# A change to a kernel

A Trainium2 kernel in Tile for eight cores. Each change is traced through the code before it is run; then its result is given, and at the end why.

## The inputs

From the reference program:

~~~python
D_MODEL = 2048
BATCH = 1
SEQ = 256
DEPTH = 2
CHUNK = 64
N_META = 16
N_MIXERS = 2
N_S5_LAYERS = (DEPTH + 1) // 2
N_ATT_LAYERS = DEPTH // 2
EPS = 1e-6
S5_WIDTH = D_MODEL // 2
S5_GROUP = 16
S5_GROUPS = S5_WIDTH // S5_GROUP
S5_STATE = 64
DT_MIN = 1e-3
DT_MAX = 1e-1
HEAD_DIM = 64
N_HEADS = D_MODEL // HEAD_DIM
N_KV = N_HEADS // 8
GQA = N_HEADS // N_KV
Q_WIDTH = N_HEADS * HEAD_DIM
KV_WIDTH = N_KV * HEAD_DIM
WINDOW = 128
WINDOW_CHUNKS = WINDOW // CHUNK
REL_BUCKETS = 32
REL_MAX_DIST = 128
D_FF = 4 * D_MODEL
kernel_name = "hybrid_s5_swa_sink_streaming_trunk"
~~~

The reference program's inputs, by name, type and shape, before any split over the cores:

~~~text
x: bfloat16 [1, 256, 2048]
meta_tokens: bfloat16 [16, 2048]
norm_mix_gain: bfloat16 [2, 2048]
norm_mlp_gain: bfloat16 [2, 2048]
s5_w_in: bfloat16 [1, 2048, 1024]
s5_log_dt: bfloat16 [1, 64]
s5_a_re: bfloat16 [1, 64, 64]
s5_a_im: bfloat16 [1, 64, 64]
s5_b_re: bfloat16 [1, 64, 64, 16]
s5_b_im: bfloat16 [1, 64, 64, 16]
s5_c_re: bfloat16 [1, 64, 16, 64]
s5_c_im: bfloat16 [1, 64, 16, 64]
s5_d: bfloat16 [1, 1024]
s5_w_glu: bfloat16 [1, 1024, 1024]
s5_b_glu: bfloat16 [1, 1024]
s5_w_out: bfloat16 [1, 1024, 2048]
attn_w_qkv: bfloat16 [1, 2048, 2560]
attn_q_gain: bfloat16 [1, 64]
attn_k_gain: bfloat16 [1, 64]
attn_sinks: bfloat16 [1, 32]
attn_w_o: bfloat16 [1, 2048, 2048]
rel_bias_table: bfloat16 [32, 32]
mlp_w1: bfloat16 [2, 2048, 8192]
mlp_w2: bfloat16 [2, 8192, 2048]
~~~

## The kernel

This version passes the check below. Parts that the changes do not touch are left out, as marked.

~~~python
import math
import numpy as np
import concourse.bass as bass
from concourse import mybir
BF = mybir.dt.bfloat16
F16 = mybir.dt.float16
F32 = mybir.dt.float32
ACT = mybir.ActivationFunctionType
ALU = mybir.AluOpType
AX = mybir.AxisListType
ALL = ("core_a", "core_b", "hbm")
GROUPS = [list(range(8))]
EPS = 1e-6
S0 = 2.0 ** -4
S1 = 2.0 ** -6
S2 = 2.0 ** -6
MASK = -1.0e30
W = 512
RUNS = [(-280, -91, 15), (-90, -64, 14), (-63, -46, 13), (-45, -32, 12), (-31, -23, 11), (-22, -16, 10), (-15, -12, 9),
        (-11, -8, 8), (-7, -7, 7), (-6, -6, 6), (-5, -5, 5), (-4, -4, 4), (-3, -3, 3), (-2, -2, 2), (-1, -1, 1), (0, 0, 0),
        (1, 1, 17), (2, 2, 18), (3, 3, 19), (4, 4, 20), (5, 5, 21), (6, 6, 22), (7, 7, 23), (8, 11, 24), (12, 15, 25),
        (16, 22, 26), (23, 31, 27), (32, 45, 28), (46, 63, 29), (64, 90, 30), (91, 231, 31)]
# ... lines 23 to 43 left out
def kernel(tc, ins, outs):
    nc = tc.nc
    out = outs[0]
    SYNC = mybir.DependencyInfo(mybir.DependencyClass.Sync, mybir.DependencyReason.DATA)
# ... lines 48 to 52 left out
    HALF = [dict(i=0, off=0, n=144, m0=16), dict(i=1, off=144, n=128, m0=0)]
    from contextlib import ExitStack
    es = ExitStack()
    with es:
        P = es.enter_context(tc.sbuf_pool(name="persist", bufs=1))
        PSM = es.enter_context(tc.psum_pool(name="psm", bufs=3))
        PSA = es.enter_context(tc.psum_pool(name="psa", bufs=5))
        def mm(shape, dt=F32, name="mm"):
            return PSM.tile(shape, dt, tag="mm", name=name)
        def pa(shape, dt=F32, name="pa"):
            return PSA.tile(shape, dt, tag="pa", name=name)
        Ar = [P.tile([128, 4, 8 * 2 * h["n"]], F16, name=f"Ar{h['i']}") for h in HALF]
# ... lines 65 to 68 left out
        EX = [4, 2]
        H1r = [P.tile([128, 8, 2 * h["n"] + EX[h["i"]]], F16, name=f"H1r{h['i']}") for h in HALF]
        H2r = [P.tile([128, 8, 2 * h["n"] + EX[h["i"]]], F16, name=f"H2r{h['i']}") for h in HALF]
        H3r = [H2r[i][:].rearrange("p r f -> p (r f)").bitcast(BF)[:, 0:8 * 258].rearrange("p (r f) -> p r f", r=8) for i in range(2)]
        Or = [H1r[i][:].rearrange("p r f -> p (r f)")[:, 0:2048].rearrange("p (r f) -> p r f", r=8) for i in range(2)]
        DP = es.enter_context(tc.tile_pool(name="dramp", bufs=1, space=bass.MemoryType.DRAM))
        OUTr = [H1r[i][:].rearrange("p r f -> p (r f)").bitcast(BF)[:, 0:2048].rearrange("p (r f) -> p r f", r=8) for i in range(2)]
        Tdr = DP.tile([4, W], BF, name="Tdr")
# ... lines 77 to 79 left out
        def bcast(dst, src, pat, rearr=False):
            s = cc.sems[sem_i[0]]
            sem_i[0] += 1
            inc = cc.remote_dma_broadcast_einops(dst, src, remote_sem=s, **({"rearrange": pat} if rearr else {"repeat": pat}))
            cc.wait_inc(s, inc, acquire=[dst])
        ident_b = P.tile([128, 128], BF, name="ident_b")
        ident_f = P.tile([128, 128], F32, name="ident_f")
        ident_h = P.tile([128, 128], F16, name="ident_h")
        ones_b = P.tile([128, 128], BF, name="ones_b")
        flip_b = P.tile([128, 128], BF, name="flip_b")
        ones_f = P.tile([128, 128], F32, name="ones_f")
        I32 = mybir.dt.int32
        tmp_rs = P.tile([128, 2, 8], F32, name="tmp_rs")
        def rsqrt_steps(y, x, shape, iters=2, tmp=None):
            p, n = shape
            t = (tmp if tmp is not None else tmp_rs[:, 0, :])[0:p, 0:n]
            out_ = [lambda: nc.vector.tensor_scalar(out=t.bitcast(I32), in0=x.bitcast(I32), scalar1=1, scalar2=None, op0=ALU.logical_shift_right),
                    lambda: nc.vector.tensor_scalar(out=y.bitcast(I32), in0=t.bitcast(I32), scalar1=-1.0, scalar2=float(0x5F3759DF), op0=ALU.mult, op1=ALU.add)]
            for _ in range(iters):
                out_ += [lambda: nc.vector.tensor_mul(t, y, y),
                         lambda: nc.vector.scalar_tensor_tensor(out=t, in0=t, scalar=-0.5, in1=x, op0=ALU.mult, op1=ALU.mult),
                         lambda: nc.vector.scalar_tensor_tensor(out=y, in0=t, scalar=1.5, in1=y, op0=ALU.add, op1=ALU.mult)]
            return out_
        def rsqrt(*a, **k):
            for f in rsqrt_steps(*a, **k):
                f()
        def weave(small, big):
            n = max(len(small), len(big))
            for q in range(n):
                for lst in (small, big):
                    for f in lst[q * len(lst) // n:(q + 1) * len(lst) // n]:
                        f()
        w1t = [P.tile([128, 16, 256], BF, name=f"w1_{j}") for j in range(4)]
        w2t = [P.tile([128, 16, 256], BF, name=f"w2_{j}") for j in range(4)]
        hT1 = P.tile([128, 2, 272], F32, name="hT1")
        hT2 = P.tile([128, 2, 272], F32, name="hT2")
        bias = P.tile([128, 4, 288], BF, name="bias")
        sink = P.tile([128, 4], F32, name="sink")
        nsink = P.tile([128, 4], F32, name="nsink")
        gml = P.tile([128, 2, 2], F32, name="gml")
        gmx = P.tile([128, 2], F32, name="gmx")
        qkg = P.tile([128, 1], F32, name="qkg")
# ... lines 122 to 124 left out
        def wload(dst, src, lag=4):
            ins_ = nc.sync.dma_start(out=dst, in_=src)
            if gate[0] is not None:
                tc.add_manual_dep(ins_.ins, gate[0].ins.name, SYNC, reason="gate")
            dma_log.append(ins_)
            if len(dma_log) > lag:
                tc.add_manual_dep(ins_.ins, dma_log[-lag - 1].ins.name, SYNC, reason="pace")
            return ins_
        SP5 = tc.sbuf_pool(name="s5pool", bufs=1)
        S = SP5.__enter__()
        V = nc.vector
        ET = mybir.EngineType
        MAN = {ET.PE, ET.DVE, ET.Activation, ET.Pool}
        ms_front = tc.manual_schedule(engines=MAN)
        ms_front.__enter__()
        MAGIC = 12582912.0
        TWO_PI = 6.283185
        NT = 145
        par_b = S.tile([128, 3, 4], BF, name="par_b")
        xm = S.tile([16, 2048], BF, name="xm", tag="tXM")
        xt = [S.tile([128, 2048], BF, name=f"xt{j}", tag=f"tX{j}") for j in range(2)]
        xm2 = S.tile([128, 256], BF, name="xm2")
        win_b = S.tile([128, 16, 128], BF, name="win_b", tag="tWB")
        gk = S.tile([128, 16], BF, name="gk")
        Bn = S.tile([128, 2, 4, 16], BF, name="Bn")
        cn = S.tile([128, 2, 2, 64], BF, name="cn")
        dcol = S.tile([128, 2], BF, name="dcol")
        xsl = [S.tile([128, 256], BF, name=f"xsl{j}") for j in range(2)]
        xsm = S.tile([16, 256], BF, name="xsm")
# ... lines 154 to 178 left out
        def load_mlp_w1(l, tiles, js, nq=2, lag=4):
            m = 16 // nq
            for t, j in zip(tiles, js):
                for q in range(nq):
                    wload(t[:, m * q:m * q + m, :], w1v[l][:, m * q:m * q + m, 256 * j:256 * j + 256], lag)
        def load_mlp_w2(l, tiles, js, nq=2, lag=4):
            m = 8 // nq
            for t, j in zip(tiles, js):
                tv = t[:].rearrange("p (r e) n -> p r e n", e=2)
                for q in range(nq):
                    for e in range(2):
                        wload(tv[:, m * q:m * q + m, e, :], w2v[l, j, :, m * q:m * q + m, e, :], lag)
        gtmp = P.tile([128, 6], BF, name="gtmp")
        qkt = P.tile([128, 2], BF, name="qkt")
        sinkb = P.tile([128, 4], BF, name="sinkb")
        tabb = S.tile([32, 4], BF, name="tabb")
        oneh = S.tile([32, W], BF, name="oneh")
        qkf = P.tile([128, 2], F32, name="qkf")
# ... lines 197 to 212 left out
        hpi = S.tile([128, 1], F32, name="hpi")
        V.memset(hpi[:], math.pi / 2.0)
        stx = S.tile([128, 3], F32, name="stx")
        rx = S.tile([128, 3], F32, name="rx")
        V.memset(stx[:, 2:3], 2048.0)
        nhalf = S.tile([128, 3], F32, name="nhalf")
        V.memset(nhalf[:], -0.5)
        junk = S.tile([128, 2048], BF, name="junk", tag="tsq")
        warm = S.tile([128, 2], F32, name="warm")
        nc.scalar.activation(out=warm[:, 0:1], in_=hpi[:], func=ACT.Exp)
        nc.gpsimd.memset(ident_f[:], 0.0)
        nc.gpsimd.affine_select(out=ident_f[:], in_=ident_f[:], compare_op=ALU.not_equal, fill=1.0, base=0, pattern=[[-1, 128]], channel_multiplier=1)
        nc.gpsimd.dma_start(out=gk[:], in_=ins["norm_mix_gain"][0].rearrange("(p k) -> p k", k=16))
        iot = S.tile([128, NT], F32, name="iot")
        nc.gpsimd.iota(iot[:], pattern=[[1, NT]], base=0, channel_multiplier=0, allow_small_or_imprecise_dtypes=True)
        Bd = S.tile([128, 2, 4 * 160], BF, name="Bd")
        nc.gpsimd.memset(Bd[:], 0.0)
        grp = S.tile([128, 16], F32, name="grp")
        nc.gpsimd.memset(grp[:], 1.0)
        nc.gpsimd.affine_select(out=grp[:], in_=grp[:], compare_op=ALU.is_ge, fill=0.0, base=0, pattern=[[-8, 16]], channel_multiplier=1)
        nc.gpsimd.affine_select(out=grp[:], in_=grp[:], compare_op=ALU.is_ge, fill=0.0, base=7, pattern=[[8, 16]], channel_multiplier=-1)
        V.tensor_copy(out=ident_b[:], in_=ident_f[:])
        V.tensor_copy(out=ident_h[:], in_=ident_f[:])
        wps = mm([128, 512], name="warm")
        for j in range(30):
            nc.tensor.matmul(wps[:, 0:128], lhsT=ones_b[:], rhs=ones_b[:], start=True, stop=True)
        G = nc.gpsimd
        gkf = S.tile([128, 16], F32, name="gkf")
        G.tensor_copy(out=gkf[:], in_=gk[:])
        xT, u16, gT, zT = {}, {}, {}, {}
        for h in HALF:
            xT[h["i"]] = S.tile([128, 16, h["n"]], BF, name=f"xT{h['i']}")
        def fill(n):
            fp = mm([128, 128], name="fill")
            for _ in range(n):
                nc.tensor.matmul(fp[:], lhsT=ones_b[:], rhs=ones_b[:], start=True, stop=True)
# ... lines 249 to 255 left out
            def copy():
                if eng:
                    nc.scalar.copy(out=dst, in_=tp[:])
                else:
                    V.tensor_copy(out=dst, in_=tp[:])
# ... lines 261 to 263 left out
        par = S.tile([128, 20, 4], F32, name="par")
        ARE, AIM, LDT, DT, LRE, LIM, MAG, TH, K_, FR, SN, CS, BRE, BIM, DEN, FRE, FIM, T1, T2, AB = [par[:, j, :] for j in range(20)]
        xx = S.tile([128, 4, NT], F32, name="xx", tag="txx")
        kk = S.tile([128, 4, NT], F32, name="kk", tag="tkk")
        ct = S.tile([128, 4, NT], F16, name="ct")
        st_ = S.tile([128, 4, NT], F16, name="st_")
        fch = [
            lambda: V.tensor_scalar(out=K_, in0=TH, scalar1=MAGIC, scalar2=MAGIC, op0=ALU.add, op1=ALU.subtract),
            lambda: V.tensor_mul(T1, ARE, ARE),
            lambda: V.tensor_sub(FR, TH, K_),
# ... lines 274 to 289 left out
        win = S.tile([128, 16, 128], F16, name="win")
        def gain_win(eng, k0, k1):
            eng.tensor_tensor(out=win[:, k0:k1, :], in0=win_b[:, k0:k1, :],
                              in1=gk[:, k0:k1].unsqueeze(2).to_broadcast([128, k1 - k0, 128]), op=ALU.mult)
        def gain_act(k):
            nc.scalar.activation(out=win[:, k, :], in_=win_b[:, k, :], func=ACT.Copy, scale=gkf[:, k:k + 1])
        mcol = S.tile([128, 1], F32, name="mcol")
        xmv = xm[:].rearrange("t (p k) -> t k p", k=16)
        transposes(0, 0, 0)
        transposes(0, 1, 0)
        V.tensor_copy(out=par[:, 0:3, :], in_=par_b[:])
        transposes(0, 2, 0)
        transposes(0, 3, 0)
        nc.scalar.activation(out=DT, in_=LDT, func=ACT.Exp)
        nc.scalar.activation(out=junk[:], in_=xt[0][:], func=ACT.Square, accum_out=stx[:, 0:1])
        tpm = mm([128, 16, 16], BF, name="xtm")
        for k in range(16):
# ... lines 307 to 309 left out
        V.tensor_scalar(out=TH, in0=LIM, scalar1=1.0 / (2.0 * math.pi), scalar2=None, op0=ALU.mult)
        nc.scalar.activation(out=MAG, in_=LRE, func=ACT.Exp)
        V.tensor_tensor(out=xx[:], in0=iot[:].unsqueeze(1).to_broadcast([128, 4, NT]), in1=TH.unsqueeze(2).to_broadcast([128, 4, NT]), op=ALU.mult)
        V.tensor_copy(out=xT[0][:, :, 0:16], in_=tpm[:])
        V.tensor_scalar(out=kk[:], in0=xx[:], scalar1=MAGIC, scalar2=MAGIC, op0=ALU.add, op1=ALU.subtract)
        for a in range(2):
            for ri in range(2):
                G.tensor_copy(out=Bd[64 * a:64 * a + 64, ri, :].rearrange("p (i q) -> p i q", q=160)[:, :, 16 * a:16 * a + 16], in_=Bn[64 * a:64 * a + 64, ri])
        CW = Ar[1][:, 2, 0:1920].rearrange("p (v f) -> p v f", v=3)
        dd = Ar[1][:, 3, 0:128].bitcast(BF)
        G.memset(CW, 0.0)
        BT = S.tile([128, 2, 4, 128], BF, name="BT")
# ... lines 322 to 328 left out
        for k in range(10, 12):
            gain_act(k)
        nc.scalar.activation(out=junk[:, 0:256], in_=xm2[:], func=ACT.Square, accum_out=mcol[:])
        gain_win(G, 0, 3)
        gain_win(G, 3, 6)
# ... lines 334 to 337 left out
        KORD = (6, 7, 8, 9, 0, 1, 2, 10, 11, 12, 13, 14, 15, 3, 4, 5)
        def proj(h, q0=0, q1=16):
            i, n, m0 = h["i"], h["n"], h["m0"]
            if q0 == 0:
                ups[i] = pa([128, n], name="ups")
            for q in range(q0, q1):
                k = KORD[q]
                nc.tensor.matmul(ups[i][:], lhsT=win[:, k, :], rhs=xT[i][:, k, :], start=q == 0, stop=q == 15)
# ... lines 346 to 349 left out
        V.tensor_copy(out=stx[0:16, 2:3], in_=mps[:])
        V.tensor_scalar(out=stx[:, 0:3:2], in0=stx[:, 0:3:2], scalar1=1.0 / 2048.0, scalar2=EPS, op0=ALU.mult, op1=ALU.add)
        G.tensor_tensor(out=rx[:, 0:3:2], in0=stx[:, 0:3:2], in1=nhalf[:, 0:3:2], op=ALU.pow)
        V.tensor_sub(xx[:], xx[:], kk[:])
        dgx = [S.tile([128, h["n"]], F32, name=f"dgx{h['i']}") for h in HALF]
        V.tensor_scalar(out=dgx[0][:, 16:144], in0=ident_f[:], scalar1=rx[:, 0:1], scalar2=None, op0=ALU.mult)
        V.tensor_scalar(out=dgx[0][0:16, 0:16], in0=ident_f[0:16, 0:16], scalar1=rx[0:16, 2:3], scalar2=None, op0=ALU.mult)
        V.tensor_scalar(out=kk[:].bitcast(I32), in0=xx[:].bitcast(I32), scalar1=0x7FFFFFFF, scalar2=None, op0=ALU.bitwise_and)
        for f in fch:
# ... lines 359 to 361 left out
        nc.scalar.activation(out=warm[:, 1:2], in_=hpi[:], func=ACT.Sin)
        nc.scalar.activation(out=ct[:], in_=kk[:], func=ACT.Sin, scale=-TWO_PI, bias=hpi[:])
        nc.scalar.activation(out=st_[:], in_=xx[:], func=ACT.Sin, scale=TWO_PI)
        nc.scalar.activation(out=SN, in_=FR, func=ACT.Sin, scale=TWO_PI)
        nc.scalar.activation(out=CS, in_=AB, func=ACT.Sin, scale=-TWO_PI, bias=hpi[:])
        G.memset(flip_b[:], 0.0)
        G.affine_select(out=flip_b[:], in_=flip_b[:], compare_op=ALU.not_equal, fill=1.0, base=-127, pattern=[[1, 128]], channel_multiplier=1)
        def bcast_rms(h):
            i, n, m0 = h["i"], h["n"], h["m0"]
            rps[i] = pa([128, n], name="rps")
            nc.tensor.matmul(rps[i][:, m0:n], lhsT=ones_f[:], rhs=dgx[i][:, m0:n], start=True, stop=True)
            if m0:
                nc.tensor.matmul(rps[i][:, 0:16], lhsT=ones_f[0:16, :], rhs=dgx[i][0:16, 0:16], start=True, stop=True, skip_group_check=True)
        def scale_u(h):
            i, n = h["i"], h["n"]
            rbc = S.tile([128, n], F32, name=f"rbc{i}")
            V.tensor_copy(out=rbc[:], in_=rps[i][:])
            u16[i] = Ar[1][:, 3, 128:256] if i else S.tile([128, n], F16, name="u0")[:]
            V.tensor_mul(u16[i], ups[i][:], rbc[:])
        b16, mt = {}, {}
        CT = [ct[:, :, 0:h["n"]] for h in HALF]
        ST = [st_[:, :, 0:h["n"]] for h in HALF]
        def drive(h, split):
            i, n = h["i"], h["n"]
            b16[i] = S.tile([128, 2, 4, n], F16, name=f"b16_{i}", tag="b16A" if i == 0 else "b16B")
            for ri in range(2):
                for j in range(2):
                    bps = pa([128, 2, n], name="bps")
                    for q in range(2):
                        nc.tensor.matmul(bps[:, q, :], lhsT=BT[:, ri, 2 * j + q, :], rhs=u16[i], start=True, stop=True)
                    if split and ri == 0:
                        V.tensor_copy(out=b16[i][:, ri, 2 * j:2 * j + 2, :], in_=bps[:])
                    else:
                        nc.scalar.copy(out=b16[i][:, ri, 2 * j:2 * j + 2, :], in_=bps[:])
# ... lines 396 to 400 left out
        mt[0] = S.tile([128, 4, 4, 144], F16, name="mt0", tag="tXM")
        mt[1] = S.tile([128, 4, 4, 128], F16, name="mt1")
        w16 = [S.tile([128, 2, 4, HALF[0]["n"]], F16, name="w16_0", tag="tX0"), None]
        pr = [S.tile([128, 4, 4, HALF[0]["n"]], F16, name="pr0", tag="tWB"), None]
# ... lines 405 to 413 left out
        Cc = S.tile([128, 2, 4, 16], F32, name="Cc")
# ... lines 415 to 420 left out
        df = S.tile([128, 2], F32, name="df")
        G.tensor_copy(out=df[:], in_=dcol[:])
        nc.scalar.activation(out=dd, in_=ident_f[:], func=ACT.Copy, scale=df[:, 0:1])
        fill(50)
        T4 = Ar[1][0:4, 3, 256:256 + W].bitcast(BF)
# ... lines 426 to 434 left out
        Cf = S.tile([128, 6, 4, 16], F32, name="Cf")
        fre_b = FRE.unsqueeze(2).to_broadcast([128, 4, 16])
        fim_b = FIM.unsqueeze(2).to_broadcast([128, 4, 16])
        bgl = P.tile([128, 1], F32, name="bgl")
# ... lines 439 to 444 left out
        for v_, (src, sg) in enumerate(((4, 1.0), (4, -1.0), (5, -1.0))):
            for a in range(2):
                dst = CW[64 * a:64 * a + 64, v_].rearrange("p (i q) -> p i q", q=160)[:, :, 16 * a:16 * a + 16]
                if a:
                    nc.scalar.activation(out=dst, in_=Cf[64 * a:64 * a + 64, src], func=ACT.Copy, scale=sg)
                else:
                    G.tensor_scalar(out=dst, in0=Cf[64 * a:64 * a + 64, src], scalar1=sg, scalar2=None, op0=ALU.mult)
        G.tensor_scalar(out=bgl[:], in0=df[:, 1:2], scalar1=0.5, scalar2=None, op0=ALU.mult)
        nc.scalar.activation(out=junk[:], in_=xt[1][:], func=ACT.Square, accum_out=stx[:, 1:2])
        def scan(i, ri, js, src):
            n = HALF[i]["n"]
            for j in js:
                init = 0.0 if i == 0 else wi[:, ri, j:j + 1]
                V.tensor_tensor_scan(out=w16[i][:, ri, j, :], data0=MAG[:, j:j + 1].to_broadcast([128, n]), data1=src[:, j, :],
                                     initial=init, op0=ALU.mult, op1=ALU.add)
        def emit_y(h):
            i, n = h["i"], h["n"]
# ... lines 462 to 467 left out
                    nc.tensor.matmul(yps[:], lhsT=CW[:, v_, 128 * j:128 * j + 128], rhs=pr[i][:, q, j, :], start=False, stop=(qi == 3 and j == 3))
            gT[i] = P.tile([128, n], F16, tag="gT", bufs=2, name=f"g{i}")
            last = nc.scalar.activation(out=gT[i][:], in_=yps[:], func=ACT.Gelu_apprx_tanh)
            bcast(Gr[i], gT[i][:], "R p f -> S p R f")
            if i == 0:
                gate[0] = last
                wload(w1t[2][:, 12:16, :], w1v[0][:, 12:16, 512:768], 3)
                for q in range(4):
                    wload(w1t[3][:, 4 * q:4 * q + 4, :], w1v[0][:, 4 * q:4 * q + 4, 768:1024], 3)
                gate[0] = None
                load_mlp_w2(0, w2t[0:2], range(2), 2, 3)
                load_mlp_w2(0, w2t[2:4], range(2, 4), 2)
        scan(0, 0, range(4), m1)
        V.tensor_mul(pr[0][:, 0], CT[0], w16[0][:, 0])
        V.tensor_sub(m3, m3, m4)
        G.tensor_mul(pr[0][:, 2], ST[0], w16[0][:, 0])
        scan(0, 1, range(4), m3)
        V.tensor_mul(pr[0][:, 1], ST[0], w16[0][:, 1])
        V.tensor_mul(pr[0][:, 3], CT[0], w16[0][:, 1])
        emit_y(HALF[0])
        xc2()
        xc3()
        w16[1] = S.tile([128, 2, 4, HALF[1]["n"]], F16, name="w16_1", tag="tX1")
        pr[1] = Ar[1][:, 1, :].rearrange("p (q j f) -> p q j f", q=4, j=4)
        V.tensor_scalar(out=stx[:, 1:2], in0=stx[:, 1:2], scalar1=1.0 / 2048.0, scalar2=EPS, op0=ALU.mult, op1=ALU.add)
        G.tensor_tensor(out=rx[:, 1:2], in0=stx[:, 1:2], in1=nhalf[:, 1:2], op=ALU.pow)
        wi = S.tile([128, 2, 4], F32, name="wi")
        wl = S.tile([128, 4, 4], F32, name="wl")
        c144, s144 = ct[:, :, 144], st_[:, :, 144]
        V.tensor_mul(wl[:, 0], w16[0][:, 0, :, 143], c144)
        V.tensor_mul(wl[:, 1], w16[0][:, 1, :, 143], s144)
        V.tensor_mul(wl[:, 2], w16[0][:, 1, :, 143], c144)
        V.tensor_mul(wl[:, 3], w16[0][:, 0, :, 143], s144)
        V.tensor_sub(wi[:, 0], wl[:, 0], wl[:, 1])
        V.tensor_add(wi[:, 1], wl[:, 2], wl[:, 3])
        V.tensor_scalar(out=dgx[1][:], in0=ident_f[:], scalar1=rx[:, 1:2], scalar2=None, op0=ALU.mult)
        V.tensor_scalar(out=gml[:, 0, :], in0=gtmp[:, 0:2], scalar1=S0, scalar2=None, op0=ALU.mult)
        V.tensor_scalar(out=gml[:, 1, :], in0=gtmp[:, 2:4], scalar1=S2, scalar2=None, op0=ALU.mult)
        V.tensor_scalar(out=gmx[:], in0=gtmp[:, 4:6], scalar1=S1, scalar2=None, op0=ALU.mult)
        proj(HALF[1])
        def glu(h):
            i, n = h["i"], h["n"]
            sp = pa([128, n], name="glu")
            for r in range(8):
                nc.tensor.matmul(sp[:], lhsT=wglu[:, r, :], rhs=Gr[i][:, r, :], start=r == 0, stop=r == 7)
            th = P.tile([128, n], F32, tag="th", name=f"th{i}")
            nc.scalar.activation(out=th[:], in_=sp[:], func=ACT.Tanh, scale=0.5, bias=bgl[:])
            zT[i] = P.tile([128, n], F16, tag="zT", bufs=2, name=f"z{i}")
            V.scalar_tensor_tensor(out=zT[i][:], in0=th[:], scalar=1.0, in1=gT[i][:], op0=ALU.add, op1=ALU.mult)
            bcast(Zr[i], zT[i][:], "R p f -> S p R f")
        def residual(h):
            i, off, n, m0 = h["i"], h["off"], h["n"], h["m0"]
            for b in range(2):
                tp = pa([128, n], BF, name="rtp")
                if m0:
                    nc.tensor.transpose(tp[:, 0:16], xsm[:, 128 * b:128 * b + 128], ident_b[0:16, 0:16])
                nc.tensor.transpose(tp[:, m0:n], xsl[i][:, 128 * b:128 * b + 128], ident_b[:])
                nc.scalar.copy(out=hT1[:, b, off:off + n], in_=tp[:])
        hooks = {}
        def at(key, ins_):
            if key in hooks:
                gate[0] = ins_
                hooks.pop(key)()
                gate[0] = None
        def send_h(h, hT, c0, n, m0, dst, gains, dt, tag, pe=0.0):
            i = h["i"]
            ex = 4 if m0 else 2
            pay = P.tile([128, 2 * n + ex], dt, tag=f"pay{i}{dt}", name=f"pay{tag}{i}")
            sq = P.tile([128, 2, n], BF, tag="sqh", name=f"sq{tag}{i}")
            if m0:
                V.memset(pay[:, 2 * n + 2:2 * n + 4], 0.0)
            nc.scalar.activation(out=sq[:, 0], in_=hT[:, 0, c0:c0 + n], func=ACT.Square)
            nc.scalar.activation(out=pay[:, 0:n], in_=hT[:, 0, c0:c0 + n], func=ACT.Copy, scale=gains[:, 0:1])
            nc.vector.tensor_mul(sq[:, 1], hT[:, 1, c0:c0 + n], hT[:, 1, c0:c0 + n])
            nc.vector.tensor_scalar(out=pay[:, n:2 * n], in0=hT[:, 1, c0:c0 + n], scalar1=gains[:, 1:2], scalar2=None, op0=ALU.mult)
            yield pe, 0.3 if tag == "h3" and i == 1 else 0.95
            stp = pa([128, 2], name="stp")
            for b in range(2):
                nc.tensor.matmul(stp[:, 0:1], lhsT=sq[:, b, m0:n], rhs=ones_b[:, 0:1], start=b == 0, stop=b == 1)
            pf = pay[:, 2 * n:2 * n + ex].bitcast(F32)
            if m0:
                for b in range(2):
                    nc.tensor.matmul(stp[0:16, 1:2], lhsT=sq[:, b, 0:16], rhs=ones_b[:, 0:1], start=b == 0, stop=b == 1, skip_group_check=True)
                V.tensor_copy(out=pf[0:16, 1:2], in_=stp[0:16, 1:2])
            last = V.tensor_copy(out=pf[:, 0:1], in_=stp[:, 0:1])
            bcast(dst.rearrange("p r f -> p (r f)").bitcast(I32).rearrange("p (r f) -> p r f", r=8), pay[:].bitcast(I32), "R p f -> S p R f")
            at((tag, i), last)
            if tag == "h3":
                done.add(i)
                if i == 0:
                    turn_h3(h)
            yield 0.1, 3.4
        def mean_sq(h, buf, n, m0, tag):
            i = h["i"]
            ex = 2 if m0 else 1
            ss = Q.tile([128, 2], F32, tag=f"ss{i}", name=f"ss{tag}{i}")
            f = buf.rearrange("p r f -> p (r f)").bitcast(F32).rearrange("p (r f) -> p f r", r=8)
            V.tensor_reduce(out=ss[:, 0:ex], in_=f[:, n:n + ex, :], axis=AX.X, op=ALU.add)
            V.tensor_scalar(out=ss[:, 0:ex], in0=ss[:, 0:ex], scalar1=1.0 / 2048.0, scalar2=EPS, op0=ALU.mult, op1=ALU.add)
            return ss
        def w_out(h):
            i, off, n, m0 = h["i"], h["off"], h["n"], h["m0"]
            for b in range(2):
                op = pa([128, n], name="op")
                for r in range(8):
                    nc.tensor.matmul(op[:], lhsT=wout[:, r, 128 * b:128 * b + 128], rhs=Zr[i][:, r, :], start=r == 0, stop=r == 7)
                V.scalar_tensor_tensor(out=hT1[:, b, off:off + n], in0=op[:], scalar=0.5, in1=hT1[:, b, off:off + n], op0=ALU.mult, op1=ALU.add)
        def send_h1(h):
            return send_h(h, hT1, h["off"], h["n"], h["m0"], H1r[h["i"]][:], gml[:, 0, :], F16, "h1")
        residual(HALF[0])
        bcast_rms(HALF[1])
        scale_u(HALF[1])
        fill(2)
        glu(HALF[0])
        drive(HALF[1], False)
        q1, q2, q3, q4 = [mt[1][:, q] for q in range(4)]
        G.tensor_mul(q3, CT[1], b16[1][:, 1])
        V.tensor_mul(q1, CT[1], b16[1][:, 0])
        V.tensor_mul(q2, ST[1], b16[1][:, 1])
        G.tensor_mul(q4, ST[1], b16[1][:, 0])
        V.tensor_add(q1, q1, q2)
        residual(HALF[1])
        scan(1, 0, (0, 1), q1)
        fill(24)
        w_out(HALF[0])
        sa = send_h1(HALF[0])
        next(sa)
        fill(7)
        next(sa)
        scan(1, 0, (2, 3), q1)
        V.tensor_sub(q3, q3, q4)
        scan(1, 1, range(4), q3)
        fill(40)
        V.tensor_mul(pr[1][:, 0], CT[1], w16[1][:, 0])
        V.tensor_mul(pr[1][:, 2], ST[1], w16[1][:, 0])
        V.tensor_mul(pr[1][:, 1], ST[1], w16[1][:, 1])
        V.tensor_mul(pr[1][:, 3], CT[1], w16[1][:, 1])
        V.tensor_copy(out=qkf[:], in_=qkt[:])
        V.tensor_copy(out=sink[:], in_=sinkb[:])
        V.tensor_scalar(out=nsink[:], in0=sink[:], scalar1=-1.0, scalar2=None, op0=ALU.mult)
        V.tensor_scalar(out=qkg[:], in0=qkf[:, 0:1], scalar1=qkf[:, 1:2], scalar2=0.125, op0=ALU.mult, op1=ALU.mult)
        ms_front.__exit__(None, None, None)
        SP5.__exit__(None, None, None)
        def skew(c, n):
            t = Tdr[:]
            return bass.AP(t.tensor, t.offset + c - 127, [[1, 128], [W, 4], [1, n]])
        L = es.enter_context(tc.sbuf_pool(name="late", bufs=1, reuse_waits="tile"))
        Q = L
        wqkv = L.tile([128, 16, 384], BF, name="wqkv")
        wo = L.tile([128, 16, 256], BF, name="wo")
        w1n = [L.tile([128, 16, 256], BF, name=f"w1n_{j}") for j in range(2)] + w1t[0:2]
        w2n = [L.tile([128, 16, 256], BF, name=f"w2n_{j}") for j in range(2)] + w2t[0:2]
# ... lines 620 to 622 left out
        def load_q(q):
            wload(wqkv[:, 4 * q:4 * q + 4, 0:256], qv[:, 4 * q:4 * q + 4, bass.ds(pid * 256, 256)], 3)
        def load_attn():
            load_q(0)
            load_q(1)
            wload(wqkv[:, :, 256:320], qv[:, :, bass.ds(kvo + 2048, 64)], 3)
            wload(wqkv[:, :, 320:384], qv[:, :, bass.ds(kvo + 2304, 64)], 3)
            load_q(2)
            load_q(3)
        def load_attn2():
            wload(bias[:, :, 0:272], skew(136, 272), 3)
            for q in range(4):
                wload(wo[:, 4 * q:4 * q + 4, :], wov[:, 4 * q:4 * q + 4, :], 3)
            load_mlp_w1(1, w1n[0:2], range(2), 4, 4)
        kTA = [L.tile([128, 144], F16, name=f"kTA{q}") for q in range(2)]
        kTB = [L.tile([128, 208], F16, name=f"kTB{q}") for q in range(2)]
# ... lines 639 to 642 left out
        vA = L.tile([128, 192], F16, name="vA")
        vAm = L.tile([80, 192], F16, name="vAm")
        PtA = L.tile([128, 4, 144], F16, name="PtA")
        PtB = L.tile([128, 4, 208], F16, name="PtB")
        vB = L.tile([128, 192], F16, name="vB")
        vBm = L.tile([80, 192], F16, name="vBm")
# ... lines 649 to 656 left out
        MM = 0.068
        def mlp0(h):
# ... lines 659 to 663 left out
            dgb = Q.tile([128, 2, 144], BF, tag="dg", name=f"dg{i}")
            hi = Q.tile([128, 2], BF, tag="dgh", name=f"hi{i}")
            lo = Q.tile([128, 2], F32, tag="dgl", name=f"lo{i}")
            hf = Q.tile([128, 2], F32, tag="dgf", name=f"hf{i}")
# ... lines 668 to 675 left out
            r2 = Q.tile([128, n], F32, tag="r2", name=f"r2_{i}")
            a2 = Q.tile([128, 8, n], F16, tag=f"a2{i}", name=f"a2_{i}")
            for j in range(4):
                ps = mm([128, 2, n], name="up")
                t = Q.tile([128, 2, n], F32, tag="upt", bufs=2, name="upt")
                v = Q.tile([128, 2, n], F32, tag="upv", bufs=1, name="upv")
# ... lines 682 to 689 left out
                if j == 0:
                    bp = pa([128, n], name="r2ps")
                    for q in range(2):
                        nc.tensor.matmul(bp[:, m0:n], lhsT=ones_b[:], rhs=dgb[:, q, m0:m0 + 128], start=q == 0, stop=q == 1)
                    if m0:
                        for q in range(2):
                            nc.tensor.matmul(bp[:, 0:16], lhsT=ones_b[0:16, :], rhs=dgb[0:16, q, 0:16], start=q == 0, stop=q == 1, skip_group_check=True)
                    V.tensor_copy(out=r2[:], in_=bp[:])
                nc.scalar.activation(out=t[:], in_=ps[:], func=ACT.Relu)
                E = nc.gpsimd if i else V
                E.tensor_mul(v[:], t[:], r2[:].unsqueeze(1).to_broadcast([128, 2, n]))
                last = E.tensor_mul(a2[:, 2 * j:2 * j + 2, :], v[:], t[:])
                bcast(A0r[i][j], a2[:, 2 * j:2 * j + 2, :].rearrange("p b f -> p (b f)"), "R p f -> S p R f")
                if j == 3 - 2 * i:
                    at(("up0", i), last)
                yield 8 * MM, 0.0
            ps = [mm([128, n], name="dn") for b in range(2)]
            for j, b in ((0, 0), (0, 1), (1, 0), (1, 1), (2, 0), (2, 1), (3, 0), (3, 1)):
                for k in range(16):
                    r, e = divmod(k, 2)
                    nc.tensor.matmul(ps[b][:], lhsT=w2t[j][:, k, 128 * b:128 * b + 128], rhs=A0r[i][j][:, r, n * e:n * e + n],
                                     start=j + k == 0, stop=j + k == 18)
                    if k == 7:
                        yield 8 * MM, 0.0
                if j == 3:
                    V.scalar_tensor_tensor(out=hT2[:, b, off:off + n], in0=ps[b][:], scalar=16.0, in1=hT1[:, b, off:off + n], op0=ALU.mult, op1=ALU.add)
                if j + b < 4:
                    yield 8 * MM, 0.0
            yield "lat"
            yield from send_h(h, hT2, off, n, m0, H2r[i][:], gmx, F16, "h2", 8 * MM)
        def attention(h):
            i, off, n, m0 = h["i"], h["off"], h["n"], h["m0"]
            buf = H2r[i][:]
            if i == 0:
                masks()
                V.memset(nh[:], -0.5)
            ss = mean_sq(h, buf, n, m0, "at")
            ns = 6 if m0 else 5
            st = Q.tile([128, 6], F32, tag="st", bufs=2, name="st")
            rt = Q.tile([128, 6], F32, tag="rt", bufs=2, name="rt")
            sv = Q.tile([128, 2], F32, tag="sv", bufs=2, name="sv")
            rv = Q.tile([128, 2], F32, tag="rv", bufs=2, name="rv")
            sq = Q.tile([128, 5, 66], F32, tag="sqq", name="sqq")
            V.tensor_scalar(out=sq[:, :, 64:65].rearrange("p a o -> p (a o)"), in0=ss[:, 0:1].to_broadcast([128, 5]), scalar1=EPS * S1 * S1, scalar2=None, op0=ALU.mult)
            V.tensor_scalar(out=sv[:, 0:1], in0=ss[:, 0:1], scalar1=S1 * S1, scalar2=None, op0=ALU.mult)
            if i:
                nc.gpsimd.tensor_tensor(out=rv[:, 0:1], in0=sv[:, 0:1], in1=nh[:, 0:1], op=ALU.pow)
            qpt = pa([128, 512], name="qp")
            qp = qpt[:, 0:384]
            if i == 0:
                mpt = pa([16, 128], name="mp")
                mp = mpt[:]
                sqm = Q.tile([16, 66], F32, name="sqm")
                V.tensor_scalar(out=sqm[:, 64:65], in0=ss[0:16, 1:2], scalar1=EPS * S1 * S1, scalar2=None, op0=ALU.mult)
                V.memset(st[:, 5:6], 1.0)
                V.memset(sv[:, 1:2], 1.0)
                V.tensor_scalar(out=sv[0:16, 1:2], in0=ss[0:16, 1:2], scalar1=S1 * S1, scalar2=None, op0=ALU.mult)
                nc.gpsimd.tensor_tensor(out=rv[:], in0=sv[:], in1=nh[:, 0:2], op=ALU.pow)
                mt_ = pa([128, 16], name="mt")
                for k in range(16):
                    r, b = divmod(k, 2)
                    nc.tensor.matmul(mt_[:], lhsT=wqkv[:, k, 256:384], rhs=buf[:, r, b * n:b * n + 16], start=k == 0, stop=k == 15)
                mts = Q.tile([128, 16], F32, name="mts")
                nc.scalar.copy(out=mts[:], in_=mt_[:])
                yield 0.6, 0.3
                nc.tensor.transpose(mp, mts[:], ident_f[:])
                nc.scalar.activation(out=sqm[:, 0:64], in_=mp[:, 0:64], func=ACT.Square, scale=0.125)
                V.tensor_reduce(out=st[0:16, 5:6], in_=sqm[:, 0:65], axis=AX.X, op=ALU.add)
                yield 0.1, 0.0
            for k in range(16):
                r, b = divmod(k, 2)
                nc.tensor.matmul(qp, lhsT=buf[:, r, b * n + m0:(b + 1) * n], rhs=wqkv[:, k, :], start=k == 0, stop=k == 15, skip_group_check=True)
            nc.scalar.activation(out=sq[:, :, 0:64], in_=qp[:, 0:320].rearrange("p (a d) -> p a d", d=64), func=ACT.Square, scale=0.125)
            V.tensor_reduce(out=st[:, 0:5], in_=sq[:, :, 0:65], axis=AX.X, op=ALU.add)
            nc.gpsimd.tensor_tensor(out=rt[:, 0:ns], in0=st[:, 0:ns], in1=nh[:, 0:ns], op=ALU.pow)
            if i == 0:
                nc.scalar.activation(out=vA[:, 64:128], in_=qp[:, 320:384], func=ACT.Copy, scale=rv[:, 0:1])
                nc.scalar.activation(out=vB[0:64, 64:128], in_=qp[64:128, 320:384], func=ACT.Copy, scale=rv[64:128, 0:1])
            else:
                nc.scalar.activation(out=vB[64:128, 64:128], in_=qp[0:64, 320:384], func=ACT.Copy, scale=rv[0:64, 0:1])
                nc.scalar.activation(out=vBm[0:64, 64:128], in_=qp[64:128, 320:384], func=ACT.Copy, scale=rv[64:128, 0:1])
            qn = Q.tile([128, 6, 64], F16, tag="qn", bufs=2, name="qn")
            V.tensor_scalar(out=qn[:, 4:6, :], in0=qp[:, 256:320].unsqueeze(1).to_broadcast([128, 2, 64]), scalar1=rt[:, 4:5], scalar2=None, op0=ALU.mult)
            if i == 0:
                km = Q.tile([16, 2, 64], F16, name="km")
                nc.scalar.activation(out=km[:], in_=mp[:, 0:64].unsqueeze(1).to_broadcast([16, 2, 64]), func=ACT.Copy, scale=rt[0:16, 5:6])
                nc.scalar.activation(out=vAm[0:16, 64:128], in_=mp[:, 64:128], func=ACT.Copy, scale=rv[0:16, 1:2])
                nc.scalar.activation(out=vBm[64:80, 64:128], in_=mp[:, 64:128], func=ACT.Copy, scale=rv[0:16, 1:2])
            V.tensor_tensor(out=qn[:, 0:4, :], in0=qp[:, 0:256].rearrange("p (a d) -> p a d", d=64), in1=rt[:, 0:4].unsqueeze(2).to_broadcast([128, 4, 64]), op=ALU.mult)
            yield 3.2, 2.6
            vt = vA if i == 0 else vB
            tkt = pa([128, 144], F16, name="tk")
            tq = pa([128, 2, 128], F16, name="tq")
            nc.tensor.transpose(tkt[:, 16:144], qn[:, 4:6, :].rearrange("p a d -> p (a d)"), ident_h[:])
            if i == 0:
                nc.tensor.transpose(tkt[:, 0:16], km[:].rearrange("p a d -> p (a d)"), ident_h[0:16, 0:16])
            for j in (0, 1):
                nc.tensor.transpose(tq[:, j, :], qn[:, 2 * j:2 * j + 2, :].rearrange("p a d -> p (a d)"), ident_h[:])
            if i == 0:
                for q in range(2):
                    s = slice(64 * q, 64 * q + 64)
                    V.tensor_copy(out=kTA[q][s, :], in_=tkt[s, :])
                kT, bs, nk = kTA, bias[:, :, 128:272], 144
            else:
                for q in range(2):
                    s = slice(64 * q, 64 * q + 64)
                    V.tensor_copy(out=kTB[q][s, 64:192], in_=tkt[s, 16:144])
                kT, bs, nk = kTB, bias[:, :, 80:288], 208
            qT = Q.tile([128, 2, 128], F16, tag="qT", bufs=2, name="qT")
            nc.scalar.activation(out=qT[:], in_=tq[:], func=ACT.Copy, scale=qkg[:])
            yield 0.27 + 0.05 * (1 - i), 0.8
            Pt = (PtA, PtB)[i]
            mx = Q.tile([128, 4], F32, tag="mx", bufs=2, name="mx")
            nm = Q.tile([128, 4], F32, tag="nm", bufs=2, name="nm")
            sm = Q.tile([128, 4], F32, tag="sm", bufs=2, name="sm")
            ek = Q.tile([128, 4], F32, tag="ek", bufs=2, name="ek")
            for pr_ in range(2):
                sp = pa([128, 2, nk], name="sp")
                c2 = slice(2 * pr_, 2 * pr_ + 2)
                for q in range(2):
                    nc.tensor.matmul(sp[:, q, :], lhsT=qT[:, pr_, :], rhs=kT[q][:], start=True, stop=False)
                    nc.tensor.matmul(sp[:, q, :], lhsT=flip_b[:], rhs=bs[:, 2 * pr_ + q, :], start=False, stop=True)
                V.tensor_reduce(out=mx[:, c2], in_=sp[:], axis=AX.X, op=ALU.max)
                V.scalar_tensor_tensor(out=nm[:, c2], in0=mx[:, c2], scalar=-1.0, in1=nsink[:, c2], op0=ALU.mult, op1=ALU.min)
                V.tensor_add(ek[:, c2], sink[:, c2], nm[:, c2])
                for q in range(2):
                    hh = 2 * pr_ + q
                    nc.scalar.activation(out=Pt[:, hh, 0:nk], in_=sp[:, q, :], func=ACT.Exp, bias=nm[:, hh:hh + 1], accum_out=sm[:, hh:hh + 1])
                    if q == 0:
                        nc.scalar.activation(out=ek[:, c2], in_=ek[:, c2], func=ACT.Exp)
            for pr_ in range(2):
                c2 = slice(2 * pr_, 2 * pr_ + 2)
                V.tensor_add(sm[:, c2], sm[:, c2], ek[:, c2])
                V.reciprocal(sm[:, c2], sm[:, c2])
                for q in range(2):
                    hh = 2 * pr_ + q
                    V.tensor_scalar(out=Pt[:, hh, 0:nk], in0=Pt[:, hh, 0:nk], scalar1=sm[:, hh:hh + 1], scalar2=None, op0=ALU.mult)
            if i == 0:
# ... lines 828 to 839 left out
            pT1 = Q.tile([128, 4, 128], F16, tag="pT1", bufs=2, name="pT1")
            pT2 = Q.tile([128, 4, 128], F16, tag="pT2", bufs=2, name="pT2")
# ... lines 842 to 857 left out
            oT = Q.tile([128, 256], F16, tag="oT", bufs=2, name="oT")
# ... lines 859 to 865 left out
        nh = P.tile([128, 6], F32, name="nh")
        def masks():
            V.memset(bias[64:128, :, 208:272], MASK)
            V.tensor_copy(out=bias[:, :, 272:288], in_=bias[:, :, 0:16])
        def attn_out(h):
            i, off, n, m0 = h["i"], h["off"], h["n"], h["m0"]
            c0 = off + m0
            for b in range(2):
                ps = pa([128, 128], name="wops")
                for k in range(16):
                    r, pr_ = divmod(k, 2)
                    nc.tensor.matmul(ps[:], lhsT=wo[:, k, 128 * b:128 * b + 128], rhs=Or[i][:, r, 128 * pr_:128 * pr_ + 128], start=k == 0, stop=k == 15)
                V.tensor_add(hT2[:, b, c0:c0 + 128], hT2[:, b, c0:c0 + 128], ps[:])
                if b == 0:
                    yield 16 * MM, 0.0
            yield from send_h(h, hT2, c0, 128, 0, H3r[i], gml[:, 1, :], BF, "h3", 16 * MM)
        h3ts = {}
        late = []
        def flush_late():
            if late and late[0] is not None:
                late[0]()
            late[:] = [None]
        def turn_h3(h):
            i, off, m0 = h["i"], h["off"], h["m0"]
            tp = pa([128, 2, 128], name="h3tp")
            c0 = off + m0
            for b in range(2):
                nc.tensor.transpose(tp[:, b, :], hT2[:, b, c0:c0 + 128], ident_f[:])
            h3t = Q.tile([128, 256], F32, tag="h3t", name=f"h3t{i}")
            nc.scalar.copy(out=h3t[:], in_=tp[:].rearrange("p b f -> p (b f)"))
            h3ts[i] = h3t
        def mlp1(h):
# ... lines 898 to 903 left out
            a2 = Q.tile([128, 8, n], BF, tag=f"a2{i}", name=f"a2b_{i}")
            for j in range(4):
# ... lines 906 to 909 left out
                        nc.tensor.matmul(ps[:, mb, :], lhsT=w1n[j][:, k, 128 * mb:128 * mb + 128], rhs=buf[:, r, b * n:(b + 1) * n], start=k == 0, stop=k == 15)
                        if k == 7:
                            yield 8 * MM, 0.0
                    if mb == 0:
                        yield 8 * MM, 0.0
                t = Q.tile([128, 2, n], F32, tag="upt", bufs=2, name="upt")
                nc.scalar.activation(out=t[:], in_=ps[:], func=ACT.Relu)
                (V if i else nc.gpsimd).tensor_mul(a2[:, 2 * j:2 * j + 2, :], t[:], t[:])
                def share(j=j):
                    bcast(A1r[i][j], a2[:, 2 * j:2 * j + 2, :].rearrange("p b f -> p (b f)"), "R p f -> S p R f")
                if i == 0 and j == 3 and not late:
                    late.append(share)
                else:
                    share()
                if j < 3:
                    yield 8 * MM, 0.0
            if i:
                turn_h3(h)
            h3t = h3ts[i]
            yield 0.3 * i, 0.0
            cols = ((0, 176), (176, 256))
            dps = [mm([128, c1 - c0_], name="dn") for c0_, c1 in cols]
            fo = Q.tile([128, 256], BF, tag="fo", bufs=1, name="fo")
            dst = out[0, 128 * i:128 * i + 128, :].rearrange("p (r f) -> p r f", r=8)
            for j, c in [(j, c) for c in range(2) for j in range(4)] if i else [(j, c) for j in range(4) for c in range(2)]:
                f0, f1 = cols[c]
                if i == 0 and j == 3:
                    flush_late()
                cost = 8 * MM * (f1 - f0) / 128.0
                for k in range(16):
                    r, e = divmod(k, 2)
                    nc.tensor.matmul(dps[c][:], lhsT=A1r[i][j][:, r, n * e:n * e + n], rhs=w2n[j][:, k, f0:f1],
                                     start=j + k == 0, stop=j + k == 18)
                    if k == 7:
                        yield cost, 0.0
                if j == 3:
                    V.scalar_tensor_tensor(out=fo[:, f0:f1], in0=dps[c][:], scalar=ss[:, 0:1], in1=h3t[:, f0:f1], op0=ALU.mult, op1=ALU.add)
                    bcast(OUTr[i][:, :, f0:f1], fo[:, f0:f1], "R p f -> S p R f")
                    if i:
                        nc.sync.dma_start(out=dst[:, :, f0:f1], in_=OUTr[i][:, :, f0:f1])
                yield cost, 0.0
            if not i:
                nc.sync.dma_start(out=out[0, 128 * i:128 * i + 128, :], in_=OUTr[i].rearrange("p r f -> p (r f)"))
            yield 0.0, 0.0
        def chain(h):
            if h["i"] == 1:
                emit_y(h)
                yield 1.0, 2.8
                glu(h)
                nc.scalar.activation(out=bgl[:], in_=bgl[:], func=ACT.Exp)
                yield 0.6, 4.4
                w_out(h)
                yield from send_h1(h)
            yield "dense"
            yield from mlp0(h)
            if h["i"] == 1:
                yield "kv"
            yield from attention(h)
            yield from attn_out(h)
            yield "dense"
            yield from mlp1(h)
        done = set()
        gens = [chain(h) for h in HALF]
        ready = [0.0, 0.5]
        mode = ["dense", "lat"]
        blocked = [False, False]
        live = [True, True]
        clock = 0.0
        with tc.manual_schedule(engines=MAN):
            while any(live):
                for c in range(2):
                    if blocked[c] and 0 in done:
                        blocked[c] = False
                cand = [c for c in range(2) if live[c] and not blocked[c]]
                now = [c for c in cand if ready[c] <= clock + 1e-6]
                if not now:
                    nxt = min(ready[c] for c in cand)
                    if nxt - clock > 0.6:
                        fill(int((nxt - clock - 0.3) * 9))
                    clock = nxt
                    continue
                c = min(now, key=lambda q: (mode[q] == "dense", q))
                try:
                    y = next(gens[c])
                except StopIteration:
                    live[c] = False
                    continue
                if y == "kv":
                    blocked[c] = 0 not in done
                elif isinstance(y, str):
                    mode[c] = y
                else:
                    clock += y[0]
                    ready[c] = clock + y[1]
~~~

## The check

Each version is built for the chip and then run in the instruction-level simulator with its race detector on. The run must end, and the outputs must be finite and agree with the reference within bounds. A version can fail by a data race, a semaphore race, a deadlock, NaN or inf, wrong values, a read of memory that it has not written, or a refusal by the build. The simulator fills memory that was never written with NaN and refuses most reads of bytes that still belong to an earlier tile. Tile gives a tile its slot at its first write; tiles of one tag take their slots in the order in which the code first writes them, while other ready work may be reordered; a deadlock over slots is found when the kernel is built.

## Change 1, to the kernel above

~~~diff
--- before.py
+++ after.py
@@ -529,6 +529,7 @@
                 gate[0] = ins_
                 hooks.pop(key)()
                 gate[0] = None
+        mode = ["dense", "lat"]
         def send_h(h, hT, c0, n, m0, dst, gains, dt, tag, pe=0.0):
             i = h["i"]
             ex = 4 if m0 else 2
@@ -540,7 +541,11 @@
             nc.scalar.activation(out=pay[:, 0:n], in_=hT[:, 0, c0:c0 + n], func=ACT.Copy, scale=gains[:, 0:1])
             nc.vector.tensor_mul(sq[:, 1], hT[:, 1, c0:c0 + n], hT[:, 1, c0:c0 + n])
             nc.vector.tensor_scalar(out=pay[:, n:2 * n], in0=hT[:, 1, c0:c0 + n], scalar1=gains[:, 1:2], scalar2=None, op0=ALU.mult)
+            was = mode[i]
             yield pe, 0.3 if tag == "h3" and i == 1 else 0.95
+            mode[i] = "hot"
+            yield 0.0, 0.0
+            mode[i] = was
             stp = pa([128, 2], name="stp")
             for b in range(2):
                 nc.tensor.matmul(stp[:, 0:1], lhsT=sq[:, b, m0:n], rhs=ones_b[:, 0:1], start=b == 0, stop=b == 1)
@@ -971,7 +976,6 @@
         done = set()
         gens = [chain(h) for h in HALF]
         ready = [0.0, 0.5]
-        mode = ["dense", "lat"]
         blocked = [False, False]
         live = [True, True]
         clock = 0.0
@@ -988,7 +992,7 @@
                         fill(int((nxt - clock - 0.3) * 9))
                     clock = nxt
                     continue
-                c = min(now, key=lambda q: (mode[q] == "dense", q))
+                c = min(now, key=lambda q: (mode[q] == "dense", mode[q] != "hot", q))
                 try:
                     y = next(gens[c])
                 except StopIteration:
~~~

### Trace

1. The diff, hunk by hunk.
   - Hunk 1: creates `mode = ["dense", "lat"]` ahead of `send_h`. It is a Python list and touches no buffer.
   - Hunk 2: inside `send_h`, saves `was`, sets `mode[i] = "hot"`, adds a third suspension `yield 0.0, 0.0`, and restores the mode. It sits between the writes of `pay`/`sq` and the `stp` matmuls (tag `pa`), the copies into `pf`, and the `bcast` with its semaphore.
   - Hunk 3: removes the later creation of `mode`.
   - Hunk 4: the pick key becomes `(mode[q] == "dense", mode[q] != "hot", q)`.

2. Name check. Does `send_h` see the same list as the loop? Both lie in `kernel`, and `mode` is now bound once, before the definition. The loop writes `mode[c] = y` into that list. The names resolve.

3. Key check. For cores c=0 dense and c=1 hot, the keys are (True, True, 0) and (False, False, 1), so 1 is picked. With 0 hot and 1 "lat", they are (False, False, 0) and (False, True, 1), so 0 is picked. Every case has a total order because `q` is last. A hot chain becomes ready with `ready[c] = clock + 0.0`, so it is taken at once, and nothing loops for ever: one further `next` restores `was`.

4. Callers inside the scheduler. `yield from send_h1(h)` in `chain`, `yield from send_h(...)` in `mlp0` and in `attn_out` all run the generator to its end, so one more suspension costs one more trip. There the three stops are: after the payload, at the hot point, and after the `bcast`. The value `(0.0, 0.0)` is a tuple, so `clock += y[0]` works. Between the payload and the `stp` matmuls the other chain may emit other instructions; the hot flag makes that less likely at the second stop.

5. The caller outside the scheduler. In the front section stand `sa = send_h1(HALF[0])`, `next(sa)`, `fill(7)`, `next(sa)`. How far does each `next` go?
   - Before the change: the first `next` emits the memset of `pay`, two squares and the two payload halves, then stops at `yield pe, ...`. The second emits the `stp` matmuls, the `pf` copies, the `bcast` into `H1r[0]`, `at(("h1", 0), last)`, then stops at `yield 0.1, 3.4`.
   - After the change: the first stops at the same place. The second resumes, sets `mode[0] = "hot"`, and stops at `yield 0.0, 0.0`. It emits no instruction.

6. Is `sa` advanced later? The next printed lines are `scan(1, 0, (2, 3), q1)` and so on, and `sa` appears nowhere else in the printed code. `chain(HALF[0])` does not call `send_h1`: its block `if h["i"] == 1:` is skipped, so it goes to `yield "dense"` and then `mlp0(h)`. That yield also resets `mode[0]` from the leftover "hot" to "dense", so the scheduler is not upset.

7. Consequence in memory. For half 0, n = 144 and `H1r[0]` is [128, 8, 292] F16. Its payload comes from the single call `bcast(dst..., pay[:]...)` with `dst = H1r[0]`; that call is now never traced. The other writers of these bytes among the printed lines are views made from the same tile: `Or[0]` (2048 F16 columns) and `OUTr[0]`, filled in or after attention and at the end of `mlp1`, both later than `mlp0` of half 0.

8. Who reads it? `mlp0` is partly left out, and its lines reading the buffer are not printed. However `send_h1` names `H1r[h["i"]][:]` as the delivery for the residual stream, the up projection's `ps` needs it, and `bcast(A0r[0][j], ...)` carries its result. The send exists for no other printed consumer. Whether a left-out line also uses `H1r[0]` as scratch is not shown.

9. Other losses at the same point. `at(("h1", 0), last)` is skipped, so a hook under that key would not run and its weight loads would be missing; the hook table is left out. The `pay` and `sq` tiles have no reader, which holds no slot for ever. One `sem_i` increment is skipped and also its `wait_inc`, so increments and waits fall away together, identically on all eight cores; no wait is left unmet by that.

10. The other half is complete: for half 1, `chain` runs `send_h1` whole, so `H1r[1]` is written.

11. Weighing. The fault is certain on every schedule: the first half's send stops one step short and its broadcast is missing, so the first-layer MLP of half 0 takes up bytes of `H1r[0]` that nothing has written. In memory filled with NaN that is met as a read of unwritten memory. A less likely face of the same fault is NaN or wrong values further on. The forecast is a failure by an unwritten read.

Verdict before the run: it reads memory that it has not written, or goes out of bounds (chance of passing: 3 in 100).

### Result

The version read memory that it had not written, or went out of bounds.

~~~text
concourse.bass_interp.WorkerFailure: Worker process crashed during simulation: 1 (exit code 1), 2 (exit code 1), 3 (exit code 1), 4 (exit code 1), 6 (exit code 1), 7 (exit code 1), 8 (exit code 1)
Worker 1 raised RuntimeError: Attempt to read data for sbuf tensor H1r0_105 (id: 8) accessed memory that's uninitialized
(The other workers' errors are in this exception's `raised`, and on stderr.)
~~~

## Trying a fix

Steps 5 and 7 of the trace already found this fault. The message's H1r0_105, unwritten when worker 1 read it, is the tile `H1r[0]`: the second `next(sa)` of the front section stops at the new `yield 0.0, 0.0`, so the send's `bcast` is never traced. The repair must supply one further `next(sa)` there.

~~~diff
--- before.py
+++ after.py
@@ -600,4 +600,5 @@
         fill(7)
         next(sa)
+        next(sa)
         scan(1, 0, (2, 3), q1)
         V.tensor_sub(q3, q3, q4)
~~~

The third `next(sa)` restores `mode[0]` to "dense" and emits the `stp` matmuls, the `pf` copies, the `bcast` and the hook, at the place and in the order of the passing kernel. The other sends run whole under `yield from`. What remains is the new pick order in the scheduler: with both engine orders manual, a shifted interleaving of the chains could close a cycle over `pa` slots or shared tags. That risk looks small. Chance of passing: 88 in 100.

The patched version passed the check.

The run confirms that the third `next(sa)` cures the fault; the patched version was not run on a chip. All of the change stays, and no other printed caller needs mending. The forecast's "new pick order in the scheduler" is false: a chain that is picked and turns hot is ready at the unchanged clock and holds the lowest key, so it is picked again before the other chain emits anything. The forecast's "both engine orders" is a miscount: `MAN` names four engines. Its hook is not there either: `hooks` is empty at that call, so `at` does nothing.

## Why change 1 failed

A Python generator runs only to its next `yield`, so a caller that counts its `next` calls must match the number of stops. That rule is Python's, and nothing of the chip enters into it. Before the change `send_h` suspended once between payload and send, and the two hand-written calls were just enough to emit both parts. The callers that use `yield from` need no such count.

A chip would be harmed too (not run): half 0's payload would never be sent, so the first MLP would likely compute from leftover SBUF bytes, by way of left-out lines of `mlp0`.

The trace in hindsight. The forecast was right. Step 5 decided it, by counting the two `next` calls against the new yield, and step 6 closed it by finding no later advance of `sa`. The patched version, which adds only one `next(sa)`, passed and so bears both out.

Step 3 says "cores" where `c` numbers the chains of the two halves; the keys that it works out are right. Step 4 says that the flag makes other instructions less likely at the second stop; by the printed key none can come in there.

Step 8 rested on left-out lines of `mlp0` for the reader. The message settles that the buffer is read unwritten, but not by which line. Step 9's worry over a hook under ("h1", 0) is empty: `hooks = {}` is printed, no line is left out between it and the second `next(sa)`, and none there adds an entry. Step 11's less likely alternative, NaN or wrong values further on, did not come first.

To carry over. When a yield is added to a generator, count the stops against every caller that advances it by a fixed number of `next` calls, and check what the last such call no longer emits.
